# A change to a kernel

A Trainium2 kernel in raw Bass. Each change is traced through the code before it is run; then its result is given, and at the end why.

## The inputs

From the reference program:

~~~python
D_MODEL = 2048
BATCH = 1
SEQ = 256
DEPTH = 1
MIX_WIDTH = D_MODEL
ATTN_WIDTH = MIX_WIDTH // 2
LRU_WIDTH = MIX_WIDTH - ATTN_WIDTH
HEAD_DIM = 64
N_Q_HEADS = ATTN_WIDTH // HEAD_DIM
N_KV_HEADS = 4
Q_PER_KV = N_Q_HEADS // N_KV_HEADS
WINDOW = 128
BLOCK = 128
ROPE_THETA = 10000.0
LRU_BLOCK = 64
N_LRU_BLOCKS = LRU_WIDTH // LRU_BLOCK
CONV_WIDTH = 4
CONV_PAD_LEFT = 2
CONV_PAD_RIGHT = CONV_WIDTH - 1 - CONV_PAD_LEFT
LRU_C = 8.0
PEER_HEADS = 8
PEER_QDIM = 256
PEER_HALF = PEER_QDIM // 2
N_KEYS = 128
N_EXPERTS = N_KEYS * N_KEYS
PEER_TOPK = 16
PEER_CHUNK = 128
EPS = 1e-6
NEG = -1e30
Q_COLS = N_Q_HEADS * HEAD_DIM
KV_COLS = N_KV_HEADS * HEAD_DIM
IN_COLS = Q_COLS + 2 * KV_COLS + 2 * LRU_WIDTH
DEPTH_2 = 2
N_A_LAYERS = DEPTH_2 // 2
N_B_LAYERS = DEPTH_2 - N_A_LAYERS
SSD_EXPAND = 2
SSD_D_INNER = SSD_EXPAND * D_MODEL
SSD_HEAD_DIM = 64
SSD_N_HEADS = SSD_D_INNER // SSD_HEAD_DIM
SSD_N_GROUPS = 8
SSD_HEADS_PER_GROUP = SSD_N_HEADS // SSD_N_GROUPS
def setup_inputs(seed=0):
    out = dict(first_inputs(seed))
    for name, value in second_inputs(seed + 1).items():
        if name != "x":
            out[name + "_2"] = value
    return out
def setup_inputs(seed=0):
    import zlib
    import numpy as np
    out = dict(_drawn_inputs(seed))
    spreads = {}
    factors = {'sink': 8.0,
     'fwd_ba': 8.0,
     'fwd_bx': 8.0,
     'bwd_ba': 8.0,
     'bwd_bx': 8.0,
     'g_attn_out': 4.927,
     'g_lru_out': 5.356,
     'g_ffn': 8.0,
     'ada_b_2': 6.647,
     'ln_g_2': 3.938,
     'ln_b_2': 4.016,
     'a_conv_b_2': 8.0,
     'a_D_2': 8.0,
     'a_norm_g_2': 8.0}
    for name, (base, spread) in spreads.items():
        noise = np.random.default_rng([zlib.crc32(name.encode()), seed]).standard_normal(out[name].shape)
        drawn = base * np.exp(spread * noise) if base else spread * noise
        out[name] = __import__('jax').numpy.asarray(drawn.astype(out[name].dtype))
    for name, factor in factors.items():
        out[name] = (out[name] * factor).astype(out[name].dtype)
    return out
~~~

## The kernel

This version passes the check below. Parts that the changes do not touch are left out, as marked.

~~~python
from contextlib import ExitStack
import numpy as np
import concourse.bass as bass
from concourse import mybir
ALU = mybir.AluOpType
ACT = mybir.ActivationFunctionType
AX = mybir.AxisListType
F32 = mybir.dt.float32
F32R = mybir.dt.float32r
BF16 = mybir.dt.bfloat16
U32 = mybir.dt.uint32
ds = bass.ds
P = 128
S = 256
TT = S // P
D = 2048
# ... lines 17 to 27 left out
NK = 128
TOPK = 16
QUARTERS = 4
EB = NK // QUARTERS
# ... lines 32 to 90 left out
        self.eng, self.sem, self.n = eng, sem, 0
# ... lines 92 to 98 left out
    def wait(self, back=0):
# ... lines 100 to 111 left out
def build(nc, a, out):
    ctx = ExitStack()
    with ctx:
        def psum(name, shape, dt=F32):
            return ctx.enter_context(nc.psum_tensor(name, shape, dt))
        def sb(name, shape, dt=F32, group=None):
            return (group or ctx).enter_context(nc.sbuf_tensor(name, shape, dt))
        names = {}
        def sem(name):
            if name not in names:
                names[name] = ctx.enter_context(nc.semaphore(name))
            return names[name]
        PS = psum("PS", [P, 8, 512])
        X = sb("X", [P, TT, D])
# ... lines 126 to 151 left out
        rstd3 = pc[:, PC["rstd3"]:PC["rstd3"] + TT]
        ident = cc[:, CC["ident"]:CC["ident"] + P]
        ones = cc[:, CC["ones"]:CC["ones"] + P]
        mixer = ExitStack()
        rr = sb("rr", [P, 2, LC, S], F32, mixer)
        convT = sb("convT", [P, LC, S], F32, mixer)
        gateT = sb("gateT", [P, LC, S], F32, mixer)
        spl = sb("spl", [P, 8, 2 * LC], F32, mixer)
        half_b = sb("half_b", [P, 4 * LC], F32, mixer)
        cw = sb("cw", [P, CW.n], F32, mixer)
        sinkb = sb("sinkb", [P, NQ], F32, mixer)
        spacer = sb("spacer", [P, 16], F32, mixer)
        sm = sb("sm", [P, 8, 3, 4], F32, mixer)
        qT = sb("qT", [P, QC // P, S], F32, mixer)
        kT = sb("kT", [P, NKV, S], F32, mixer)
        pr = sb("pr", [P, 4, S], F32, mixer)
        lru = ExitStack()
        aa = sb("aa", [P, 2, LC, S], F32, lru)
        ii = sb("ii", [P, 2, LC, S], F32, lru)
        lru.close()
        y_hi = sb("y_hi", [P, KC, S], F32R, mixer)
        y_lo = sb("y_lo", [P, KC, S], F32R, mixer)
        gating = ExitStack()
        wbd = sb("wbd", [P, 4, LC, P], F32, gating)
        gating.close()
        qn = sb("qn", [P, TT, QC], F32, mixer)
        kvn = sb("kvn", [P, TT, KVC], F32, mixer)
        turning = ExitStack()
        kdup = sb("kdup", [P, TT, NKV, 2, HD], F32, turning)
        turning.close()
        pT = sb("pT", [P, 8, P], F32, mixer)
        yn = qn
        rtmp = qT
        rstdb = xtmp
        mixer.close()
        peer = ExitStack()
        slotsT = sb("slotsT", [P, 2, S], BF16, peer)
        slot_gate = sb("slot_gate", [P, 3, S], BF16, peer)
        hid0 = sb("hid0", [P, EB, S], F32, peer)
        route = ExitStack()
        pqT = sb("pqT", [P, 2 * PH, S], F32, route)
        score = sb("score", [P, TT * 2 * PH, NK], F32, route)
        topv = sb("topv", [P, TT * 2 * PH, TOPK], F32, route)
        topi = sb("topi", [P, TT * 2 * PH, TOPK], U32, route)
        topf = sb("topf", [P, TT * 2 * PH, TOPK], F32, route)
        cand = sb("cand", [P, TT * PH, TOPK, TOPK], F32, route)
        skT = cand[:, 0:PH, :, :].rearrange("p g x y -> p (g x y)").rearrange("p (i n) -> p i n", n=NK)
        pick = sb("pick", [P, TT * PH, TOPK], F32, route)
        seli = sb("seli", [P, TT * PH, TOPK], U32, route)
        selh = sb("selh", [P, 2, TT * PH, TOPK], U32, route)
        self_ = sb("self_", [P, 2, TT * PH, TOPK], F32, route)
        slots = sb("slots", [P, 3, TT * PH, TOPK], F32, route)
        rsum = sb("rsum", [P, TT * PH], F32, route)
        route.close()
        experts = ExitStack()
        hid1 = sb("hid1", [P, EB, S], F32, experts)
        hid = [hid0, hid1]
        hot1 = sb("hot1", [P, 2, 4, NK, 2], BF16, experts)
        iota2 = sb("iota2", [P, NK, 2], BF16, experts)
        hot2 = sb("hot2", [P, 2, 4, EB, 2], BF16, experts)
        hot2_gate = sb("hot2_gate", [P, 2, 3, 4, EB, 2], BF16, experts)
        ada = sb("ada", [P, 3, ADA], F32, experts)
        acc_up = sb("acc_up", [P, 2, ADA], F32, experts)
# ... lines 215 to 220 stand in the diff
        final.close()
        peer.close()
        ssd = ExitStack()
        xbc = sb("xbc", [P, BC, S], F32, ssd)
        spreading = ExitStack()
        gate_diag = sb("gate_diag", [P, 2, D], F32R, spreading)
        ada_a = sb("ada_a", [P, 3, ADA], F32, spreading)
        ada_acc_a = sb("ada_acc_a", [P, 3, ADA], F32, spreading)
        spreading.close()
        stepping = ExitStack()
        dtt = sb("dtt", [SHEADS, 5, S], F32, stepping)
        cbuf = sb("cbuf", [P, 2, S], F32, stepping)
        stepping.close()
        xd = sb("xd", [P, 2, TT, 512], F32, ssd)
        causal = sb("causal", [P, 384], F32, ssd)
        dts = sb("dts", [SHEADS, 2, S], F32, ssd)
        zt = sb("zt", [P, 2, S], F32, ssd)
        dtn = sb("dtn", [P, TT, SHEADS], F32, ssd)
        acn = sb("acn", [P, TT, SHEADS], F32, ssd)
        for_dt = ExitStack()
        w_dt = sb("w_dt", [P, KC, SHEADS], F32, for_dt)
        for_dt.close()
        sq = sb("sq", [P, 4, S], F32, ssd)
        for_dt = ExitStack()
        w_dt_hi = sb("w_dt_hi", [P, KC, SHEADS], F32R, for_dt)
        w_dt_lo = sb("w_dt_lo", [P, KC, SHEADS], F32R, for_dt)
        for_dt.close()
        cbm = sb("cbm", [P, 2, 384], F32, ssd)
        ex = sb("ex", [P, 2, 384], F32, ssd)
        mm_ = sb("mm_", [P, 2, 384], F32, ssd)
        ada_z = sb("ada_z", [P, 3, ADA], F32, ssd)
        ada_acc_z = sb("ada_acc_z", [P, 3, ADA], F32, ssd)
        rg = sb("rg", [P, SG * S], F32, ssd)
        decay_rows = sb("decay_rows", [P, 4, S], F32, ssd)
        decay_kept = nc.dram_tensor("decay_kept", (SHEADS, S), F32).ap()
        ssd.close()
        norms = ExitStack()
        Y = sb("Y", [P, TT, D], F32, norms)
        rows = sb("rows", [P, 2, D], F32, norms)
        norms.close()
        dil = ExitStack()
        k2T = sb("k2T", [P, DG * DH, S], F32, dil)
        v2n = sb("v2n", [P, TT, DG * DH * P], F32, dil)
        xt2_hi = sb("xt2_hi", [P, KC, S], F32R, dil)
        xt2_lo = sb("xt2_lo", [P, KC, S], F32R, dil)
        cd = sb("cd", [P, CD.n], F32, dil)
        sm2 = sb("sm2", [P, 2, 8], F32, dil)
        segments = ExitStack()
        ada_k = sb("ada_k", [P, 3, ADA], F32, segments)
        ada_acc_k = sb("ada_acc_k", [P, 3, ADA], F32, segments)
        segments.close()
        zn = sb("zn", [P, TT, DH * P], F32, dil)
        dil.close()
        last = ExitStack()
        last_rows = sb("last_rows", [P, 2, D], F32, last)
        last_product = sb("last_product", [P, TT, 512], F32, last)
        last.close()
        after_q = ExitStack()
        values_kept = sb("values_kept", [P, 2 * DG * DH * S], F32, after_q)
        last_diag = sb("last_diag", [P, 2, D], F32R, after_q)
        gate_row = sb("gate_row", [P, D], F32, after_q)
        bn = sb("bn", [P, TT, 4, 6], F32, after_q)
        moments = sb("moments", [P, TT, 2], F32, after_q)
# ... lines 284 to 297 left out
        def one(tensor, i):
            return tensor[:, ds(i, 1), :].rearrange("p a s -> p (a s)")
# ... lines 300 to 319 left out
        def tile_source(name, j, u, half=0):
            if name == "a_out":
                return a[name][2 * j + u // 2][:, (u % 2) * TILE:(u % 2 + 1) * TILE]
            if name[:-1] == "up":
                return a["u_emb"][4 * j + (2 * EB * int(name[-1]) + u)]
            if name[:-1] == "down":
                return a["v_emb"][8 * j + (2 * (EB * int(name[-1]) + u - EB * half) + half)]
            return a[name][4 * j + u]
        @block.sync
        def _(sp):
            sp.dma_start(X[:, :, :], a["x"]).then_inc(x_loaded, 16)
# ... lines 331 to 355 left out
            for tt in range(TT):
                for half in range(2):
                    columns = slice(half * TILE, half * TILE + TILE)
                    sp.wait_ge(sem("out_ready"), 2 * tt + half + 1)
                    sp.dma_start(out[:, tt, columns], X[:, tt, columns]).then_inc(sem("stored"), 16)
            sp.wait_ge(sem("stored"), 64)
        @block.gpsimd
        def _(pool):
# ... lines 364 to 397 left out
            pool.wait_ge(sem("peer_added"), 2 * QUARTERS)
# ... lines 399 to 447 left out
        def _(pe):
            def three(o, w_h, w_l, x_h, x_l, start, stop):
                pe.matmul(o, w_h, x_h, start=start, stop=False, skip_group_check=True)
                pe.matmul(o, w_h, x_l, start=False, stop=False, skip_group_check=True)
                return pe.matmul(o, w_l, x_h, start=False, stop=stop, skip_group_check=True)
# ... lines 453 to 517 left out
            def rows_body(name, j, first, stop, ahead=None):
                for u in range(4):
# ... lines 520 to 525 left out
                    for tt in range(TT):
                        for g in range(2):
                            o = PS[:, tt * 4 + (u % 2) * 2 + g, :]
                            t, c = slice(tt * P, tt * P + P), slice(g * 512, g * 512 + 512)
                            pe.matmul(o, st_hi[:, s, t], w_hi[:, u, c], start=first and s == 0, stop=False,
                                      skip_group_check=True)
                            pe.matmul(o, st_lo[:, s, t], w_hi[:, u, c], start=False, stop=False,
                                      skip_group_check=True)
                            last = pe.matmul(o, st_hi[:, s, t], w_lo[:, u, c], start=False, stop=stop and s == 1,
                                             skip_group_check=True)
# ... lines 536 to 542 left out
            def turn(n, by=None):
                for c in range(KC):
                    if c >= 8:
                        pe.wait_ge(xt_lo_done, KC * n + c - 7)
                    for tt in range(TT):
                        o, x = PS[:, c % 8, tt * P:tt * P + P], X[:, tt, c * P:c * P + P]
# ... lines 549 to 614 left out
            def values(n):
# ... lines 616 to 619 left out
                for i in range(4):
                    for kc in range(2):
                        last = pe.matmul(PS[:, 6, i * HD:i * HD + HD], pT[:, 2 * i + kc, :],
                                         kvn[:, kc, NKV * HD + g * HD:NKV * HD + g * HD + HD],
                                         start=kc == 0, stop=kc == 1, skip_group_check=True)
# ... lines 625 to 637 left out
            scores(7)
            values(6)
            turn_probs(7)
            pe.wait_ge(sem("lru_squared"), 1)
            for c in range(LC):
                last = pe.matmul(PS[:, 7, 0:S], ones, rr[:, 1, c, :], start=c == 0, stop=c == LC - 1)
            last.then_inc(sem("lru_summed"), 1)
            values(7)
            def out_tile(t):
                half, m = t // 16, t % 16
                pe.wait_ge(lo_done, 4 * FIRST_BODY["w_out"] + t + 1)
                if half == 0:
                    pe.wait_ge(sem("y_low"), m + 1)
                chunk = (m + LC) % KC
                for tt in range(TT):
                    for g in range(2):
                        o = PS[:, 4 * half + 2 * tt + g, :]
                        t_, c = slice(tt * P, tt * P + P), slice(g * 512, g * 512 + 512)
                        pe.matmul(o, y_hi[:, chunk, t_], w_hi[:, t % 4, c], start=m == 0, stop=False,
                                  skip_group_check=True)
                        pe.matmul(o, y_lo[:, chunk, t_], w_hi[:, t % 4, c], start=False, stop=False,
                                  skip_group_check=True)
                        last = pe.matmul(o, y_hi[:, chunk, t_], w_lo[:, t % 4, c], start=False, stop=m == 15,
                                         skip_group_check=True)
                last.then_inc(tile_used, 1)
            pe.wait_ge(act_free, 2 + ACT_BLOCKS["gate"] + 8)
            pe.wait_ge(sem("scores_read"), 8)
            for t in range(4):
                out_tile(t)
            pe.wait_ge(sem("diag_done"), 2)
            pe.wait_ge(sem("lru_root"), 1)
            for c in range(LC):
                for tt in range(TT):
                    last = pe.matmul(PS[:, 4 + c // 2, (c % 2) * S + tt * P:(c % 2) * S + tt * P + P],
                                     yn[:, tt, c * P:c * P + P], diag[:, tt, :], start=True, stop=True)
            last.then_inc(sem("y_turned"), 1)
            for t in range(4, 32):
                out_tile(t)
            pe.wait_ge(sem("x1_done"), 1)
            pe.wait_ge(sem("diag_done"), 3)
            turn(1, lambda tt: diag[:, tt, :])
            turned_blocks("w_pq", act_free, ACT_BLOCKS["w_pq"], 1)
            pe.wait_ge(sem("keys_loaded"), 16)
            pe.wait_ge(act_free, 2 + ACT_BLOCKS["w_pq"] + 16)
            for tt in range(TT):
                for i in range(2 * PH):
                    last = pe.matmul(PS[:, 4 * tt + i // 4, (i % 4) * NK:(i % 4 + 1) * NK],
                                     pqT[:, i, tt * P:tt * P + P], skT[:, i, :], start=True, stop=True)
            last.then_inc(sem("keys_scored"), 1)
            pe.wait_ge(sem("scores_out"), 2)
            def up_body(name, j):
                for b in range(2):
                    pe.wait_ge(act_free, 2 * j + (ACT_BLOCKS[name] + b + 1))
                    block_product(name, j, b, PS[:, b, 0:S])
            with pe.Fori(0, 13) as j:
                up_body("up0", j)
            pe.wait_ge(sem("slots_done"), 1)
            for what in range(3):
                for tt in range(TT):
                    last = pe.transpose(PS[:, 2 + what, tt * P:tt * P + P],
                                        slots[:, what, tt * PH:(tt + 1) * PH, :].rearrange("p h k -> p (h k)"), ident)
            last.then_inc(sem("slots_turned"), 1)
            with pe.Fori(13, 16) as j:
# ... lines 701 to 706 stand in the diff
                for t in range(8):
                    for part in range(3):
                        last = pe.matmul(PS[:, bank, t * EB:(t + 1) * EB], hot1[:, r, t // 2, :, t % 2],
                                         hot2_gate[:, r, part, t // 2, :, t % 2], start=part == 0, stop=part == 2,
                                         skip_group_check=True)
                last.then_inc(sem("gates_spread"), 1)
            def ada_sum(stage, count, acc):
                for q in range(count):
                    pe.wait_ge(sem(f"ada_used{q}"), ADA_LOADS[stage, q] + 17)
                for q in range(count):
                    for c in range(4):
                        last = pe.matmul(PS[:, 7, 4 * q + c:4 * q + c + 1], acc[:, q, c * P:c * P + P],
                                         ones[:, 0:1], start=True, stop=True, skip_group_check=True)
                last.then_inc(sem("ada_summed"), 1)
            def up_stage(quarter, n_before):
                up = f"up{quarter}"
                if quarter > 1:
# ... lines 724 to 730 stand in the diff
                if quarter > 1:
                    pe.wait_ge(sem("peer_added"), 2 * quarter - 2)
                    ada_sum(f"down{quarter - 2}", 3, acc_down)
# ... lines 734 to 740 stand in the diff
                pe.wait_ge(stage_lo_done, 4 * j + (CHUNKS[name] + u + 1))
                for tt in (1, 0):
                    if tt == 0 and last_block:
                        pe.wait_ge(act_free, last_block)
                    for g in range(2):
                        o = PS[:, 4 * half + 2 * tt + g, :]
                        t, c = slice(tt * P, tt * P + P), slice(g * 512, g * 512 + 512)
                        pe.matmul(o, st(st_hi, st2_hi, u)[:, t], w_hi[:, u, c], start=start, stop=False,
                                  skip_group_check=True)
                        pe.matmul(o, st(st_lo, st2_lo, u)[:, t], w_hi[:, u, c], start=False, stop=False,
                                  skip_group_check=True)
                        last = pe.matmul(o, st(st_hi, st2_hi, u)[:, t], w_lo[:, u, c], start=False, stop=stop,
                                         skip_group_check=True)
                last.then_inc(tile_used, 1)
            def down_stage(quarter, n_before, spreading, sums):
                down = f"down{quarter}"
                if quarter:
                    pe.wait_ge(sem("peer_added"), 2 * quarter - 1)
                pe.wait_ge(sem("gates_applied"), 2 + EB * (quarter + 1))
                def body(j, half, **at_end):
                    for u in range(4):
                        if spreading and u in ((0, 1) if half == 0 else (1, 3)):
                            b = u if half == 0 else u // 2
                            spread(2 * j + b, n_before, b, 4 - 2 * half + b)
                        down_tile(down, j, u, half)
                def first_body(half):
                    for u in range(4):
                        if spreading and u in ((0, 1) if half == 0 else (1, 3)):
                            b = u if half == 0 else u // 2
                            if half:
                                pe.wait_ge(sem("peer_added"), 2 * quarter + 1)
                            spread(16 * half + b, n_before, b, 4 - 2 * half + b)
                        last_block = None
                        if half == 0 and u == 0 and quarter < 3:
                            last_block = 2 + ACT_BLOCKS[f"up{quarter + 1}"] + EB
                        down_tile(down, 8 * half, u, half, start=u == 0, last_block=last_block)
                first_body(0)
                if sums:
                    if quarter:
                        pe.wait_ge(sem("peer_added"), 2 * quarter)
                    ada_sum(f"up{quarter + 1}", 2, acc_up)
                with pe.Fori(1, 7) as j:
                    body(j, 0)
                for u in range(4):
                    if spreading and u < 2:
                        spread(14 + u, n_before, u, 4 + u)
                    down_tile(down, 7, u, 0, stop=u == 3)
                if quarter:
                    pe.wait_ge(sem("peer_added"), 2 * quarter)
                if sums:
                    pe.wait_ge(sem("mod_done"), 2 * quarter + 1)
                if spreading:
                    pe.wait_ge(sem("gates_applied"), 2 + n_before + 16)
                first_body(1)
                with pe.Fori(9, 15) as j:
                    body(j, 1)
                if spreading:
                    for b in range(2):
                        spread(30 + b, n_before, b, 2 + b)
                for u in range(4):
                    down_tile(down, 15, u, 1, stop=u == 3)
            up_stage(1, 0)
            down_stage(0, 0, False, True)
            up_stage(2, EB)
            down_stage(1, 0, False, True)
            up_stage(3, 2 * EB)
            down_stage(2, 3 * EB, True, True)
# ... lines 808 to 820 left out
            def turn_group(g):
                bank = 0 if g else 5
# ... lines 823 to 827 left out
                for tt in range(TT):
                    for c in range(4):
                        last = pe.transpose(PS[:, bank + tt, c * P:c * P + P], xbc[:, 4 * g + c, tt * P:tt * P + P], ident)
                last.then_inc(sem("xs_turned"), 1)
            def cb_group(g):
                bank = 0 if g else 4
                if g:
                    pe.wait_ge(sem("xd_done"), 2 * g + 2)
                pe.matmul(PS[:, bank, 0:S], xbc[:, g + XC, 0:P], xbc[:, g + XC + SG, :],
                          start=True, stop=True, skip_group_check=True)
                pe.matmul(PS[:, bank, S:S + P], xbc[:, g + XC, P:S], xbc[:, g + XC + SG, P:S],
                          start=True, stop=True, skip_group_check=True).then_inc(sem("cb_product"), 1)
            def group_sum(g, bank=1):
# ... lines 841 to 843 left out
                pe.matmul(PS[:, bank, 0:S], ones, sq[:, 0, :], start=True, stop=True, skip_group_check=True)\
# ... lines 845 to 852 left out
            def y_head(n):
# ... lines 854 to 860 left out
                pe.matmul(PS[h, o, 0:S], xd[:, g % 2, 0, k * 64:k * 64 + 64], mm_[:, k % 2, 0:S], start=True, stop=False,
                          skip_group_check=True)
                pe.matmul(PS[h, o, P:S], xd[:, g % 2, 1, k * 64:k * 64 + 64], mm_[:, k % 2, S:S + P],
                          start=False, stop=True, skip_group_check=True).then_inc(sem("y_product"), 1)
# ... lines 865 to 912 left out
            def turn_shifted(c):
                if c >= 4:
                    pe.wait_ge(xt_lo_done, 4 * KC + c - 3)
                for tt in range(TT):
                    last = pe.transpose(PS[:, 4 + c % 4, tt * P:tt * P + P], X[:, tt, c * P:c * P + P], ident)
# ... lines 918 to 936 left out
            def head_scores(h):
# ... lines 938 to 941 left out
                for g in range(DG):
                    pe.matmul(PS[:, 2, g * P:g * P + P], q_st[:, g, 0:P], k2T[:, h + g * DH, 0:P],
                              start=True, stop=True, skip_group_check=True)
                    last = pe.matmul(PS[:, 3 + g // 2, (g % 2) * S:(g % 2) * S + S], q_st[:, g, P:S],
                                     k2T[:, h + g * DH, :], start=True, stop=True, skip_group_check=True)
# ... lines 947 to 955 left out
            def head_values(h):
# ... lines 957 to 959 left out
                for g in range(DG):
                    pe.matmul(PS[:, 7, 0:P], pT2[:, g, :], v2n[:, 0, h * P + g * 1024:h * P + g * 1024 + P],
                              start=g == 0, stop=g == DG - 1, skip_group_check=True)
                for g in range(DG):
                    for kt in range(2):
                        last = pe.matmul(PS[:, 7, P:2 * P], pT2[:, 3 + 2 * g + kt, :],
                                         v2n[:, kt, h * P + g * 1024:h * P + g * 1024 + P],
                                         start=g == 0 and kt == 0, stop=g == DG - 1 and kt == 1,
                                         skip_group_check=True)
# ... lines 969 to 986 left out
            def out_tile(i):
# ... lines 988 to 990 left out
                for k in range(2):
                    chunk = 2 * pair + k
                    for tt in range(TT):
                        o, t, c = PS[:, 2 * part + tt, :], slice(tt * P, tt * P + P), slice(k * 512, k * 512 + 512)
                        pe.matmul(o, o_hi[:, chunk, t], w_hi[:, i % 4, c], start=chunk == 0, stop=False,
                                  skip_group_check=True)
                        pe.matmul(o, o_lo[:, chunk, t], w_hi[:, i % 4, c], start=False, stop=False,
                                  skip_group_check=True)
                        last = pe.matmul(o, o_hi[:, chunk, t], w_lo[:, i % 4, c], start=False, stop=chunk == DH - 1,
                                         skip_group_check=True)
# ... lines 1001 to 1029 left out
        def _(act):
# ... lines 1031 to 1071 left out
            for tt in range(TT):
                act.activation(PS[:, 0:4, :].rearrange("p b n -> p (b n)"), X[:, tt, :], ACT.Square,
# ... lines 1074 to 1195 left out
            def half_squares(tt, half, before=0):
                act.wait_ge(sem("x_half"), before + 2 * half + tt + 1)
                act.activation(PS[:, 2 * tt:2 * tt + 2, :].rearrange("p b n -> p (b n)"),
                               X[:, tt, half * TILE:half * TILE + TILE], ACT.Square,
# ... lines 1200 to 1234 left out
            def stage_hid(quarter, chunk, u):
                act.activation(st(st_hi, st2_hi, u), one(hid[quarter % 2], chunk), ACT.Copy)\
                    .then_inc(stage_hi_done, 1)
            def up_stage(quarter):
                f = FIRST_BODY[f"up{quarter}"]
                def gelu(i, b, body):
                    act.wait_ge(tile_used, 4 * body + 2 * b + 2)
                    act.activation(one(hid[quarter % 2], i), PS[:, b, 0:S], ACT.Gelu_apprx_tanh).then_inc(act_free, 1)
                if quarter > 1:
                    act.wait_ge(stage_lo_done, CHUNKS[f"down{quarter - 2}"] + 2 * EB)
# ... lines 1245 to 1252 left out
                act.wait_ge(sem("gates_applied"), 2 + EB * quarter)
# ... lines 1254 to 1258 left out
            def down_stage(quarter, more=False):
# ... lines 1260 to 1273 left out
                for u in range(4):
                    high(f + 16, u)
                    if more and u == 0:
                        act.wait_ge(sem("gates_applied"), 2 + EB * (quarter + 2))
# ... lines 1278 to 1302 left out
            def silu(i, b):
                act.wait_ge(sem("conv_done"), i + 1)
                act.activation(one(xbc, i), cbuf[:, b, :], ACT.Silu,
                               bias=pc[:, ds(i + PC["a_conv_b"], 1)]).then_inc(sem("conv_read"), 1)
# ... lines 1307 to 1343 left out
            def sum_out(g, bank=1):
                act.wait_ge(sem("group_summed"), g + 1)
                act.activation(rg[:, g * S:(g + 1) * S], PS[:, bank, 0:S], ACT.Copy).then_inc(sem("sums_out"), 1)
# ... lines 1347 to 1394 left out
            def layer_norm(n, name):
# ... lines 1396 to 1399 left out
                for tt in range(TT):
                    act.wait_ge(sem("ln_in"), TT * n + tt + 1)
                    act.activation(scrap, X[:, tt, :], ACT.Copy, accum_out=stat[:, tt:tt + 1]).then_inc(sem("ln_sum"), 1)
                    act.wait_ge(sem("ln_sum"), TT * n + tt + 1)
                for tt in range(TT):
                    act.wait_ge(sem("ln_mean"), TT * n + tt + 1)
                    act.activation(scrap, X[:, tt, :], ACT.Square, bias=stat[:, 2 + tt:3 + tt],
# ... lines 1407 to 1414 left out
            def values_out(g):
                act.wait_ge(tile_used, 4 * f + 8 * g + 8)
                bank = 2 * (g % 2)
                act.activation(v2n[:, :, g * 512:(g + 1) * 512], PS[:, bank:bank + 2, :], ACT.Copy)\
# ... lines 1419 to 1490 left out
        def _(dve):
# ... lines 1492 to 1594 left out
            def recurrent(i, b):
                convolve(one(convT, i), PS[:, b, 0:S], lambda t: pc[:, ds(4 * i + (PC["conv_w"] + t), 1)], 2)
                link(dve.tensor_scalar(one(convT, i), one(convT, i), pc[:, ds(i + PC["conv_b"], 1)], None, ALU.add))
# ... lines 1598 to 1646 left out
            def maxima(n):
# ... lines 1648 to 1655 left out
                link(dve.tensor_reduce(sm[:, n, 0, :], sc[:, :, :], AX.X, ALU.max))
# ... lines 1657 to 1704 left out
            def add_columns(tt, half):
                x = X[:, tt, half * TILE:half * TILE + TILE]
# ... lines 1707 to 1745 left out
            dve.wait_ge(sem("scores_out"), 2)
            workk = pqT[:, :, :].rearrange("p c s -> p (c s)").rearrange("p (i n) -> p i n", n=NK)
            best(lambda i: score[:, i, :], lambda i: workk[:, i, :], lambda i: topv[:, i, :], lambda i: topi[:, i, :],
                 TT * 2 * PH)
            v = topv[:, :, :].rearrange("p (g h) k -> p g h k", h=2)
            G = TT * PH
            for tt in range(TT):
                g = slice(tt * PH, (tt + 1) * PH)
                link.post(dve.tensor_tensor(cand[:, g, :, :],
                                            v[:, g, 0, :].unsqueeze(3).to_broadcast([P, PH, TOPK, TOPK]),
                                            v[:, g, 1, :].unsqueeze(2).to_broadcast([P, PH, TOPK, TOPK]), ALU.add))
            link(dve.tensor_copy(topf[:, :, :], topi[:, :, :]))
            left = score[:, :, :].rearrange("p c s -> p (c s)").rearrange("p (i n) -> p i n", n=TOPK * TOPK)
            best(lambda i: cand[:, i, :, :].rearrange("p x y -> p (x y)"), lambda i: left[:, i, :],
                 lambda i: pick[:, i, :], lambda i: seli[:, i, :], G)
            link.post(dve.tensor_scalar(selh[:, 0, :, :], seli[:, :, :], 4, None, ALU.logical_shift_right))
            link(dve.tensor_scalar(selh[:, 1, :, :], seli[:, :, :], 15, None, ALU.bitwise_and))
            link(dve.tensor_copy(self_[:, :, :, :], selh[:, :, :, :]))
            link(dve.tensor_tensor(selh[:, 0, :, :].bitcast(F32), pick[:, :, :],
                                   pick[:, :, 0:1].to_broadcast([P, G, TOPK]), ALU.subtract))
            dve.tensor_copy(pick[:, :, :], selh[:, 0, :, :].bitcast(F32)).then_inc(sem("pick_shifted"), 1)
            f = topf[:, :, :].rearrange("p (g h) k -> p g h k", h=2)
            match = pqT[:, :, :].rearrange("p c s -> p (c s)").rearrange("p (i x y) -> p i x y", x=TOPK, y=TOPK)
            sixteen = cc[:, CC["iota16"]:CC["iota16"] + TOPK]
            for h in range(2):
                link(dve.tensor_tensor(match, sixteen.unsqueeze(1).unsqueeze(1).to_broadcast([P, G, TOPK, TOPK]),
                                       self_[:, h, :, :].unsqueeze(3).to_broadcast([P, G, TOPK, TOPK]), ALU.is_equal))
                link(dve.tensor_tensor(match, match, f[:, :, h, :].unsqueeze(2).to_broadcast([P, G, TOPK, TOPK]), ALU.mult))
                link(dve.tensor_reduce(slots[:, h, :, :], match, AX.X, ALU.add))
            dve.wait_ge(sem("pick_exp"), 1)
            link(dve.tensor_reduce(rsum[:, :], pick[:, :, :], AX.X, ALU.add))
            link(dve.reciprocal(rsum[:, :], rsum[:, :]))
            dve.tensor_tensor(slots[:, 2, :, :], pick[:, :, :], rsum[:, :].unsqueeze(2).to_broadcast([P, G, TOPK]),
                              ALU.mult).then_inc(sem("slots_done"), 1)
            dve.wait_ge(sem("silu_c_done"), 1)
            dve.wait_ge(sem("slot_gate_high"), 1)
            rest = xtmp[:, 0, :]
            link(dve.tensor_tensor(rest, PS[:, 4, 0:S], slot_gate[:, 0, :], ALU.subtract))
            link(dve.tensor_copy(slot_gate[:, 1, :], rest))
            dve.tensor_tensor(slot_gate[:, 2, :], rest, slot_gate[:, 1, :], ALU.subtract)\
                .then_inc(sem("route_over"), 1)
            dve.wait_ge(sem("route_over"), 2)
            for slot in range(3):
                dve.sem_inc(sem(f"ada_used{slot}"), 1)
            dve.sem_inc(sem("gates_applied"), 2)
            def key_rows(n, n_before, base, r):
                dve.wait_ge(sem("gates_spread"), n + (n_before + 1))
                def match(o, first, w, row):
                    shape = [P, 4, w, 2]
                    return dve.tensor_tensor(o, iota2[:, first:first + w, :].unsqueeze(1).to_broadcast(shape),
                                             slotsT[:, row, ds(8 * n, 8)].rearrange("p (a b) -> p a b", b=2)
                                             .unsqueeze(2).to_broadcast(shape), ALU.is_equal)
                match(hot2[:, r, :, :, :], base, EB, 1).then_inc(sem("keys_matched"), 1)
                match(hot1[:, r, :, :, :], 0, NK, 0).then_inc(sem("hot_done"), 1)
                dve.wait_ge(sem("keys_matched"), n + (n_before + 1))
                for part in range(3):
                    last = dve.tensor_tensor(hot2_gate[:, r, part, :, :, :], hot2[:, r, :, :, :],
                                             slot_gate[:, part, ds(8 * n, 8)].rearrange("p (a b) -> p a b", b=2)
                                             .unsqueeze(2).to_broadcast([P, 4, EB, 2]), ALU.mult)
                last\
                    .then_inc(sem("hot_done"), 1)
            def apply(n, n_before, quarter, bank):
                dve.wait_ge(sem("gates_spread"), n + (n_before + 3))
# ... lines 1809 to 1814 stand in the diff
                dve.wait_ge(sem(f"ada_used{slot}"), k + (n + 1))
                dve.scalar_tensor_tensor(acc[:, slot, :], buffer[:, slot, :], silu_c[:, ds(k, 1)], acc[:, slot, :],
                                         ALU.mult, ALU.add).then_inc(sem(f"ada_used{slot}"), 1)
            def mod_add(first, n, column, sums):
                dve.wait_ge(sem("ada_summed"), sums)
                return dve.tensor_tensor(mod[:, first:first + n], PS[:, 7, column:column + n],
                                         pc[:, PC["ada_b"] + first:PC["ada_b"] + first + n], ALU.add)
            def up_stage(quarter, n_before, next_spread=None):
                f = FIRST_BODY[f"up{quarter}"]
                down = f"down{quarter - 1}"
                link(dve.memset(acc_up[:, :, :], 0.0))
                def body(j):
                    for u in range(4):
# ... lines 1828 to 1834 stand in the diff
                    body(j)
                if quarter > 1:
                    q = quarter - 2
                    mod_add(24 * q // 2 + 12, 12, 0, 2 * q + 2).then_inc(sem("mod_done"), 1)
                with dve.Fori(3, 15) as j:
# ... lines 1840 to 1846 stand in the diff
                    stage_hid(quarter - 1, u, u, u)
                for slot in range(2):
                    ada_product(f"up{quarter}", 15, slot, ada, acc_up)
                if next_spread:
                    for r in range(2):
                        key_rows(r, *next_spread, r)
                low(f + 16, 2)
                low(f + 16, 3)
            def stage_hid(quarter, chunk, seq, u):
                dve.wait_ge(stage_hi_done, seq + (CHUNKS[f"down{quarter}"] + 1))
                dve.tensor_tensor(st(st_lo, st2_lo, u), one(hid[quarter % 2], chunk), st(st_hi, st2_hi, u).bitcast(F32),
                                  ALU.subtract).then_inc(stage_lo_done, 1)
            def add_half(quarter, half):
                dve.wait_ge(tile_used, 4 * (FIRST_BODY[f"down{quarter}"] + 8 * half + 8))
                if quarter:
                    dve.wait_ge(sem("peer_added"), 2 * quarter - 1 + half)
                if quarter == 3:
                    for tt in range(TT):
                        add_columns(tt, half)
                    dve.wait_ge(sem("x_half"), 2 * half + 6)
                    dve.sem_inc(sem("peer_added"), 1)
                    return
                for tt in (1, 0):
                    x = X[:, tt, half * TILE:half * TILE + TILE]
                    last = dve.tensor_tensor(x, x, banks(4 * half + 2 * tt, 2), ALU.add)
                last.then_inc(sem("peer_added"), 1)
            def down_stage(quarter, n_before=0, spreading=False, sums=False, products=True, next_spread=None, more=False):
                f = FIRST_BODY[f"down{quarter}"]
                if products:
                    link(dve.memset(acc_down[:, :, :], 0.0))
                def body(j, first_chunk, half):
                    for u in range(4):
                        low(j + (f + 1), u)
                        stage_hid(quarter, first_chunk + u, 4 * j + (4 + u), u)
                        if spreading and u in ((0, 1) if half == 0 else (1, 3)):
                            b = u if half == 0 else u // 2
                            key_rows(2 * j + (2 + b), n_before, 3 * EB, b)
                            apply(2 * j + b, n_before, 3, 4 - 2 * half + b)
                        if products and u:
                            ada_product(f"down{quarter}", j, u - 1, ada, acc_down)
                with dve.Fori(0, 3) as j:
                    body(j, 4 * j + 4, 0)
                if sums:
                    link.post(mod_add(4 * quarter, 4, 0, 2 * quarter + 1))
                    mod_add(72 + 4 * quarter, 4, 4, 2 * quarter + 1).then_inc(sem("mod_done"), 1)
                if sums and quarter == 2:
                    dve.wait_ge(sem("mod_done"), 5)
                    dve.tensor_scalar(mod[:, 16:32], mod[:, 16:32], 1.0, None, ALU.add).then_inc(sem("mod_done"), 1)
                with dve.Fori(3, 7) as j:
                    body(j, 4 * j + 4, 0)
                body(7, 0, 0)
                add_half(quarter, 0)
                with dve.Fori(8, 15) as j:
                    body(j, 4 * j - 28, 1)
                if spreading:
                    low(f + 16, 0)
                    for b in range(2):
                        apply(30 + b, n_before, 3, 2 + b)
                    dve.wait_ge(sem("gates_applied"), 2 + n_before + EB)
                for u in range(4):
                    if not (spreading and u == 0):
                        low(f + 16, u)
                    if more:
# ... lines 1910 to 1917 left out
            dve.wait_ge(act_free, 2 + ACT_BLOCKS["up0"] + EB)
            dve.wait_ge(lo_done, 4 * (FIRST_BODY["up1"] + 1))
            up_stage(1, 0)
            down_stage(0, sums=True, next_spread=(EB, EB))
            up_stage(2, EB)
            down_stage(1, sums=True, next_spread=(2 * EB, 2 * EB))
            up_stage(3, 2 * EB, next_spread=(3 * EB, 3 * EB))
            dve.wait_ge(act_free, 2 + ACT_BLOCKS["up3"] + EB)
            down_stage(2, 3 * EB, spreading=True, sums=True, products=False, more=True)
# ... lines 1927 to 1952 left out
            def convolved_body(j):
                for b in range(2):
# ... lines 1955 to 1957 left out
                    convolve(cbuf[:, b, :], PS[:, b, 0:S], lambda t: pc[:, ds(4 * i + (PC["a_conv_w"] + t), 1)], 3)
                    dve.sem_inc(dve_free, 1)
                    dve.sem_inc(sem("conv_done"), 1)
            def rows_scaled(tt):
                dve.wait_ge(sem("rows_loaded"), 16)
                dve.scalar_tensor_tensor(X[:, tt, :], X[:, tt, :], rstd3[:, tt:tt + 1],
# ... lines 1964 to 2035 left out
            def invert_root(g):
                root_g = rg[:, ds(S * g, S)]
                dve.reciprocal(root_g, root_g).then_inc(sem("root_inverted"), 1)
                dve.wait_ge(sem("root_inverted"), g + 1)
            def norm_chunk(g, c):
                i = 4 * g + c
                return dve.scalar_tensor_tensor(one(xbc, i), one(xbc, i), pc[:, ds(i + PC["norm_g"], 1)],
                                                rg[:, ds(S * g, S)], ALU.mult, ALU.mult)
# ... lines 2044 to 2114 left out
            def layer_norm(n, signal):
# ... lines 2116 to 2121 left out
                for tt in range(TT):
                    link.wait(1 - tt)
                    dve.scalar_tensor_tensor(X[:, tt, :], X[:, tt, :], ALPHA, Y[:, tt, :], ALU.mult, ALU.add)\
                        .then_inc(sem("ln_in"), 1)
                dve.wait_ge(sem("rows_loaded"), 48)
                for tt in range(TT):
# ... lines 2128 to 2132 left out
                    link.post(dve.scalar_tensor_tensor(Y[:, tt, :], X[:, tt, :], stat[:, 2 + tt:3 + tt], rows[:, 0, :],
# ... lines 2134 to 2136 left out
                for tt in range(TT):
                    last = dve.scalar_tensor_tensor(X[:, tt, :], Y[:, tt, :], stat[:, 8 + tt:9 + tt], rows[:, 1, :],
# ... lines 2139 to 2180 left out
            def head_maxima(h):
# ... lines 2182 to 2200 left out
                link.post(dve.tensor_reduce(sm2[:, r, 0:1], sc2[:, 0:384], AX.X, ALU.max))
                link(dve.tensor_reduce(sm2[:, r, 1:2], sc2[:, 384:1152], AX.X, ALU.max))
# ... lines 2203 to 2231 left out
            def add_part(part):
# ... lines 2233 to 2238 left out
                for tt in range(TT):
                    link.wait(1)
                    link.post(dve.scalar_tensor_tensor(X[:, tt, c], X[:, tt, c], ALPHA, last_product[:, tt, :],
                                                       ALU.mult, ALU.add))
                for tt in range(TT):
                    link.wait(1)
                    link.post(dve.bn_stats(bn[:, tt, part, :], X[:, tt, c]))
# ... lines 2246 to 2264 left out
            def centred(tt, half):
                c = slice(half * TILE, half * TILE + TILE)
                link.post(dve.scalar_tensor_tensor(X[:, tt, c], X[:, tt, c], stat[:, 2 + tt:3 + tt], last_rows[:, 0, c],
                                                   ALU.add, ALU.mult))
            def finished(tt, half):
                c = slice(half * TILE, half * TILE + TILE)
                dve.scalar_tensor_tensor(X[:, tt, c], X[:, tt, c], stat[:, 8 + tt:9 + tt], last_rows[:, 1, c],
# ... lines 2272 to 2392 left out
~~~

## The check

Each version is built for the chip and then run in the instruction-level simulator with its race detector on. The run must end, and the outputs must be finite and agree with the reference within bounds. A version can fail by a data race, a semaphore race, a deadlock, NaN or inf, wrong values, a read of memory that it has not written, or a refusal by the build. The simulator fills memory that was never written with NaN and refuses most reads of bytes that still belong to an earlier tile.

## Change 1, to the kernel above

~~~diff
--- before.py
+++ after.py
@@ -215,6 +215,7 @@
         acc_down = sb("acc_down", [P, 3, ADA], F32, experts)
         st2_hi = sb("st2_hi", [P, 2, S], F32R, experts)
         st2_lo = sb("st2_lo", [P, 2, S], F32R, experts)
+        gate_sum = sb("gate_sum", [P, 2, EB, 8], F32, experts)
         experts.close()
         final = ExitStack()
         row = sb("row", [P, D], F32, final)
@@ -701,6 +702,14 @@
                 up_body("up0", j)
             pe.wait_ge(sem("route_over"), 2)
             pe.sem_inc(sem("gates_spread"), 2)
+            def spread_parts(n, n_before, r, bank):
+                pe.wait_ge(sem("hot_done"), 2 * n + (2 * n_before + 2))
+                pe.wait_ge(sem("gates_applied"), n + (n_before + 1))
+                for t in range(8):
+                    o = PS[:, bank + t // 4, (t % 4) * P:(t % 4) * P + 3 * EB]
+                    last = pe.matmul(o, hot1[:, r, t // 2, :, t % 2], hot2_gate[:, r, :, t // 2, :, t % 2],
+                                     start=True, stop=True, skip_group_check=True)
+                last.then_inc(sem("gates_spread"), 1)
             def spread(n, n_before, r, bank):
                 pe.wait_ge(sem("hot_done"), 2 * n + (2 * n_before + 2))
                 pe.wait_ge(sem("gates_applied"), n + (n_before + 1))
@@ -724,7 +733,7 @@
                     pe.wait_ge(sem("peer_added"), 2 * quarter - 3)
                 def spread_body(j):
                     for b in range(2):
-                        spread(2 * j + b, n_before, b, 2 + b)
+                        spread_parts(2 * j + b, n_before, b, 2 + 2 * b)
                         pe.wait_ge(act_free, 2 * j + (ACT_BLOCKS[up] + b + 1))
                         block_product(up, j, b, PS[:, b, 0:S])
                 spread_body(0)
@@ -734,7 +743,7 @@
                 with pe.Fori(1, 15) as j:
                     spread_body(j)
                 for b in range(2):
-                    spread(30 + b, n_before, b, 2 + b)
+                    spread_parts(30 + b, n_before, b, 2 + 2 * b)
                 up_body(up, 15)
             def down_tile(name, j, u, half, start=False, stop=False, last_block=None):
                 pe.wait_ge(lo_done, 4 * (j + FIRST_BODY[name]) + u + 1)
@@ -1809,6 +1818,14 @@
                 x = hid[quarter % 2][:, :, ds(8 * n, 8)]
                 dve.tensor_tensor(x, x, PS[:, bank, 0:8 * EB].rearrange("p (t b) -> p b t", t=8), ALU.mult)\
                     .then_inc(sem("gates_applied"), 1)
+            def apply_parts(n, n_before, quarter, b):
+                dve.wait_ge(sem("gates_spread"), n + (n_before + 3))
+                x = hid[quarter % 2][:, :, ds(8 * n, 8)]
+                parts = PS[:, 2 + 2 * b:4 + 2 * b, :].rearrange("p k n -> p (k n)")\
+                    .rearrange("p (t q e) -> p e t q", q=4, e=EB)[:, :, :, 0:3]
+                dve.tensor_reduce(gate_sum[:, b, :, :], parts, AX.X, ALU.add).then_inc(sem("gates_summed"), 1)
+                dve.wait_ge(sem("gates_summed"), n + (n_before + 1))
+                dve.tensor_tensor(x, x, gate_sum[:, b, :, :], ALU.mult).then_inc(sem("gates_applied"), 1)
             def ada_product(stage, k, slot, buffer, acc):
                 n = ADA_LOADS[stage, slot]
                 dve.wait_ge(sem(f"ada_loaded{slot}"), 16 * k + 16 * (n + 1))
@@ -1828,7 +1845,7 @@
                         low(j + (f + 1), u)
                         if u % 2 == 0:
                             key_rows(2 * j + (2 + u // 2), n_before, (quarter - 1) * EB, u // 2)
-                            apply(2 * j + u // 2, n_before, quarter - 1, 2 + u // 2)
+                            apply_parts(2 * j + u // 2, n_before, quarter - 1, u // 2)
                         else:
                             ada_product(f"up{quarter}", j, u // 2, ada, acc_up)
                 with dve.Fori(0, 3) as j:
@@ -1840,7 +1857,7 @@
                     body(j)
                 low(f + 16, 0)
                 for b in range(2):
-                    apply(30 + b, n_before, quarter - 1, 2 + b)
+                    apply_parts(30 + b, n_before, quarter - 1, b)
                 low(f + 16, 1)
                 dve.wait_ge(sem("gates_applied"), 2 + EB * quarter)
                 for u in range(4):
~~~

### Trace

1. The diff, hunk by hunk.
 - `gate_sum` `[P, 2, EB, 8]` F32 is added to the `experts` group. With `EB = 128 // 4 = 32` it takes 2·32·8·4 = 2048 bytes per partition.
 - `spread_parts` is new on PE. It issues eight matmuls with 96 output columns each, into banks `bank` and `bank+1`, and uses `hot_done`, `gates_applied` and `gates_spread`.
 - `spread_body` on PE changes from `spread(..., 2 + b)` to `spread_parts(..., 2 + 2 * b)`. Banks 2,3 become banks 2,3 (b=0) and 4,5 (b=1).
 - The tail n=30,31 gets the same change.
 - `apply_parts` is new on DVE. It reduces two banks into `gate_sum[:, b]`, increments and waits on `gates_summed`, then multiplies into `hid`.
 - The up-stage body and the DVE tail now call `apply_parts`.

2. Shapes on PE. For t=0..7 the output is bank `bank + t // 4`, columns 128·(t%4) to 128·(t%4)+96. The last one, t=7, ends at column 480, below 512, so each matmul stays in one bank. The moving operand `hot2_gate[:, r, :, t // 2, :, t % 2]` is [128, 3, 32], which is 96 elements. The stationary operand is `hot1[..., t % 2]`, 128 columns, as before. Both are BF16 in SBUF and the output is FP32 in PSUM. The free dims are 3×32 against a flat 96; the element counts match. Whether the builder wants equal dims is not printed, so nothing rests on it.

3. Accumulation flags. Each of the eight has `start=True, stop=True`, and four share a bank. A start clears the bank's has_written bits and not its data, as the Trainium skill's PSUM page states. None of the four adds later, so all four results survive.

4. Shapes on DVE. Two banks give 1024 columns = 8·4·32, viewed as `p e t q`, with q cut to 0:3. Column t·128 + q·32 + e is exactly where part q of token t lands. Column block q=3 is never written and is excluded by `0:3`. Reducing over q gives [P, 32, 8], matching `gate_sum[:, b]` and `x = hid[...][:, :, ds(8 * n, 8)]`. One PSUM input, an SBUF output and three free dims are legal for a VectorE reduction. The three parts are summed in FP32.

5. `gates_summed` count. In up1, n=0 waits for 1 and n=31 waits for 32. In up2, `n_before` = 32, so n=0 waits for 33. In up3, n=31 waits for 96. One increment precedes each wait on the same engine, so each wait equals the running total. The wait also covers the same-engine read-after-write on `gate_sum`, which the page on VectorE says the drain alone does not make safe.

6. Bank reuse within a stage. `gates_applied` starts at 2. Spread n waits for n + n_before + 1, so n=2 in up1 waits for 3, which means apply 0 has finished. Apply 0 was the reader of banks 2,3. n=3 waits for 4, apply 1, the reader of banks 4,5. n=31 waits for 32, apply 29. The `gates_applied` increment follows the wait on the reduction's `gates_summed`, so the reduction is covered.

7. Entry to up1. Bank 4 earlier held the turned gate slots, read by `PS[:, 4, 0:S]` on DVE. That read precedes `route_over`, and PE executes `pe.wait_ge(sem("route_over"), 2)` before any `spread_parts`. This one closes.

8. Entry to up2: who owns banks 4,5? `down_stage(0)` runs half 1 through `down_tile`, with `o = PS[:, 4 * half + 2 * tt + g, :]`, which is banks 4,5 for tt=0 and 6,7 for tt=1. Its last tiles are `down_tile(down, 15, u, 1, stop=u == 3)`. The sums stay there until DVE executes `add_half(0, 1)`, reading `banks(4 * half + 2 * tt, 2)` = 4..7 and raising `peer_added` from 1 to 2.

9. What PE waits for. In up2 the entry wait is `2 * quarter - 3` = 1, so only `add_half(0, 0)` (banks 0..3) is known to be finished. Then comes `spread_body(0)`. At b=0 it writes banks 2,3, which are free, and block 0 writes bank 0. At b=1, `spread_parts(1, 32, 1, 4)` writes banks 4,5. The wait `pe.wait_ge(sem("peer_added"), 2 * quarter - 2)` = 2 stands only after `spread_body(0)`, ahead of `ada_sum` in bank 7. In the old code b=1 wrote bank 3, so value 1 was enough.

10. Could another wait in n=1 supply the order? `gates_applied` ≥ 1+32+1 = 34 was reached at the end of up1 (2+32), before down 0. `act_free` in the body concerns ScalarE freeing bank b. `hot_done` ≥ 2+64+2 = 68 comes from `key_rows(1, 32, 32, 1)`, called through `next_spread=(EB, EB)` in the tail of the DVE `down_stage(0)`. If that call stands before `add_half(0, 1)`, it orders nothing for banks 4,5. If it stands after, it would put the read first.

11. Those tail lines, 1910 to 1917, are left out, so this order is not shown. The printed `key_rows` needs only `gates_spread` ≥ 34, already met (2+32), while `add_half(0, 1)` needs the last down tile on PE. The printed up tail calls `key_rows` before its final `low` calls. The later PE wait for 2 suggests that the first body was meant to run beside `add_half(0, 1)`. No printed line orders that read before the new write.

12. The same place in up3: the entry wait is `peer_added` ≥ 3, half 1 of down 1 needs 4, and `spread_parts(1, 64, 1, 4)` again hits banks 4,5. It has the same gap.

13. Exits. `down_stage` on PE first waits for `gates_applied` ≥ 2 + EB·(quarter+1): 34, 66, 98. All `apply_parts` reads of banks 2..5 are therefore finished before down tiles or the old `spread` in down 2 write them. `key_rows` is unchanged, and `hot2_gate` is still released by `gates_spread`. The exits close.

14. Space: 2048 bytes more in a group nested under `peer`. The total cannot be formed from the printed lines.

15. Weighing. Arithmetic, counts, shapes and reuse inside a stage hold. The weak place is the first trip of up2 and up3: PE overwrites banks 4,5 with `peer_added` known only to 1 (or 3), while DVE may still need `add_half(.., 1)` from those banks. A race detector would report PE's write against DVE's read there, ahead of any value comparison. The remaining doubt is the hidden place of `key_rows` in the down tail. The forecast is a data race on PSUM banks 4,5.

Verdict before the run: it fails with a data race (chance of passing: 23 in 100).

### Result

The version failed with a data race.

~~~text
PsumBankConflict: PSUM bank conflict (core 0): PE WRITE(PS) and the earlier DVE READ(PS) both use PSUM bank 4, partitions 0-31, and nothing orders them: the earlier instruction is DVE instruction #1135 and engine PE is only synchronized with DVE instructions through #1131.
Prior Instruction I-18434 : DVE TensorTensor out=[dt.float32@X_set+1024:[[4096, 128], [1, 1024]]] in=[dt.float32@X_set+1024:[[4096, 128], [1, 1024]], dt.float32@PS_set+2048:[[4096, 128], [1, 1024]]] op=AluOpType.add  update:S[peer_added]++1
Current Instruction I-5139 :  PE Matmult wait:S[gates_applied]>=34 out=[dt.float32@PS_set+2048:[[4096, 128], [1, 96]]] in=[dt.bfloat16@hot2_gate_set+768:[[1536, 128], [256, 3], [2, 32]], dt.bfloat16@hot1_set+1024:[[2048, 128], [2, 128]]] start_tensor_calc=True stop_tensor_calc=True tile_size=(128, 128) tile_position=(0, 0) 
~~~

## Trying a fix

Steps 8, 9 and 12 found this fault. The message's PE matmul with `gates_applied` >= 34 is `spread_parts(1, 32, 1, 4)`; the earlier DVE read with `peer_added` is `add_half(0, 1)`, bank 4. The entry wait must cover that second increment; up3 shares the line.

~~~diff
--- before.py
+++ after.py
@@ -731,5 +731,5 @@
                 up = f"up{quarter}"
                 if quarter > 1:
-                    pe.wait_ge(sem("peer_added"), 2 * quarter - 3)
+                    pe.wait_ge(sem("peer_added"), 2 * quarter - 2)
                 def spread_body(j):
                     for b in range(2):
~~~

PE now enters up2 at `peer_added` 2 and up3 at 4, after DVE has read banks 4 to 7, so the writes to banks 4 and 5 are ordered. The main new risk is a deadlock if a left-out line makes `add_half` with half 1 need PE work of the next up stage; its printed wait needs only finished down tiles. Counts and space stay unchanged. A hidden later fault is possible, but the printed exits and bank reuse hold. Chance of passing: 88 in 100.

The patched version passed the check.

The run confirms the order at up2; it was not run on a chip. The race is cured, but with more order than needed: the first b=0 spread (banks 2 and 3) and block 0 now wait too, and give up their overlap with `add_half(.., 1)`. So "must cover" is false: by the printed lines a wait before the b=1 spread would do. "needs only finished down tiles" omits `peer_added` >= 2 in `add_half(1, 1)`. The gap in up3 was never seen failing alone.

## Why change 1 failed

PE may write a quadrant of a PSUM bank only after the last earlier access to it by another engine, read or write, is known to be finished. In the passing kernel the b=1 spread wrote bank 3, whose reader `add_half(0, 0)` the entry value 1 covers.

The Trainium skill's PSUM page says a TensorE write beside a VectorE read in one bank and quadrant raises an error and mostly gives wrong read data. An early matmul would also overwrite down-projection sums not yet added. The results on a chip can therefore be wrong; the version was not run on one.

The trace in hindsight. The forecast was right, and by the real cause. Step 9 decided it, and step 10 correctly found that `gates_applied` ≥ 34 was already met by 2+32.

Steps 10 and 11 rested on the left-out tail of `down_stage`, where `key_rows` is called. The result settles that doubt: nothing that PE had waited for reached the read, so `hot_done` did not order the pair.

Step 12's same gap in up3 is not shown by the failing run; the patched version closes it with the entry wait for 4. The pass also settles the builder's acceptance of the 3×32 operand in step 2 and the space in step 14.

To carry over. When a change moves a PSUM write to other banks, list the last access by another engine to each new bank, in the quadrants written, at every stage entry, and check that the semaphore values already waited for cover that access, including in a peeled first trip that runs before a later wait.
